# A change to a kernel

A Trainium2 kernel in raw Bass. Each change is traced through the code before it is run; then its result is given, and at the end why.

## The inputs

From the reference program:

~~~python
D_MODEL = 1024
BATCH = 1
SEQ = 256
DEPTH = 1
DEC_BATCH = 8
DEC_SEQ = 1
PAST_LEN = 2048
PAGE_SIZE = 128
D_MIX = D_MODEL
DA = D_MIX // 2
H_A = 8
BH = DA // H_A
DB = D_MIX - DA
H_B = 4
DV = DB // H_B
DK = DV // 2
GATE_RANK = 16
GATE_TAU = 16.0
GLA_CHUNK = 64
CONV_W = 4
C_RG = 8.0
IN_COLS = 2 * DA + 2 * H_B * DK + 2 * DB + GATE_RANK
N_EXPERTS = 32
TOP_K = 4
D_FF = D_MODEL
SWIGLU_ALPHA = 1.702
SWIGLU_LIMIT = 7.0
MOE_BLOCK = 128
N_META = 16
EPS = 1e-6
kernel_name = 'hymba_rglru_gla_moe_step'
_drawn_inputs = setup_inputs
def setup_inputs(seed: int = 0) -> dict:
    key = jax.random.key(seed)
    ks = iter(jax.random.split(key, 40))
    nrm = lambda shape, scale: scale * jax.random.normal(next(ks), shape, jnp.float32)
    a_base = jax.random.uniform(next(ks), (DEPTH, DA), jnp.float32, 0.9, 0.999) ** (1.0 / C_RG)
    lam = jnp.log(a_base) - jnp.log1p(-a_base)
    return {
        'x_prompt': nrm((BATCH, SEQ, D_MODEL), 1.0),
        'x_sample': nrm((DEC_BATCH, DEC_SEQ, D_MODEL), 1.0),
        'state_conv': nrm((DEPTH, DEC_BATCH, CONV_W - 1, DA), 1.0),
        'state_lru': nrm((DEPTH, DEC_BATCH, DA), 0.5),
        'state_gla': nrm((DEPTH, DEC_BATCH, H_B, DK, DV), 0.5),
        'meta': nrm((N_META, D_MODEL), 1.0),
        'g_mix': 1.0 + nrm((DEPTH, D_MODEL), 0.02),
        'w_in': nrm((DEPTH, D_MODEL, IN_COLS), D_MODEL ** -0.5),
        'conv_w': nrm((DEPTH, CONV_W, DA), CONV_W ** -0.5),
        'conv_b': nrm((DEPTH, DA), 0.02),
        'w_rg_a': nrm((DEPTH, H_A, BH, BH), BH ** -0.5),
        'b_rg_a': nrm((DEPTH, DA), 0.02),
        'w_rg_x': nrm((DEPTH, H_A, BH, BH), BH ** -0.5),
        'b_rg_x': nrm((DEPTH, DA), 0.02),
        'lam': lam,
        'gn_a': 1.0 + nrm((DEPTH, DA), 0.02),
        'w_gate_up': nrm((DEPTH, GATE_RANK, H_B * DK), GATE_RANK ** -0.5),
        'b_gate': nrm((DEPTH, H_B * DK), 0.1),
        'gn_b': 1.0 + nrm((DEPTH, DV), 0.02),
        'w_out': nrm((DEPTH, D_MIX, D_MODEL), D_MIX ** -0.5),
        'g_ffn': 1.0 + nrm((DEPTH, D_MODEL), 0.02),
        'w_router': nrm((DEPTH, D_MODEL, N_EXPERTS), D_MODEL ** -0.5),
        'b_router': nrm((DEPTH, N_EXPERTS), 0.01),
        'w_gu': nrm((DEPTH, N_EXPERTS, D_MODEL, 2 * D_FF), D_MODEL ** -0.5),
        'b_gu': nrm((DEPTH, N_EXPERTS, 2 * D_FF), 0.02),
        'w_down': nrm((DEPTH, N_EXPERTS, D_FF, D_MODEL), D_FF ** -0.5),
        'b_down': nrm((DEPTH, N_EXPERTS, D_MODEL), 0.02),
        'g_final': 1.0 + nrm((D_MODEL,), 0.02),
    }
def setup_inputs(seed=0):
    import zlib
    import numpy as np
    out = dict(_drawn_inputs(seed))
    spreads = {}
    factors = {'b_rg_a': 5.676, 'b_rg_x': 4.087, 'b_gu': 6.325, 'b_down': 7.29, 'g_final': 3.073}
    for name, (base, spread) in spreads.items():
        noise = np.random.default_rng([zlib.crc32(name.encode()), seed]).standard_normal(out[name].shape)
        drawn = base * np.exp(spread * noise) if base else spread * noise
        out[name] = __import__('jax').numpy.asarray(drawn.astype(out[name].dtype))
    for name, factor in factors.items():
        out[name] = (out[name] * factor).astype(out[name].dtype)
    return out
~~~

## The kernel

This version passes the check below. Parts that the changes do not touch are left out, as marked.

~~~python
import concourse.bass as bass
from concourse import mybir
from contextlib import ExitStack
def hybrid_layer_kernel(nc, A, O):
    fp32 = mybir.dt.float32
    i32 = mybir.dt.int32
    ALU = mybir.AluOpType
    ACT = mybir.ActivationFunctionType
    AX = mybir.AxisListType
    P = 128
    NM = A["meta"].shape[0]
    SEQ, D = A["x_prompt"].shape[1:]
    NB = A["x_sample"].shape[0]
    TP = NM + SEQ
    NT = TP + NB
# ... lines 16 to 19 left out
    EPS = 1e-6
# ... lines 21 to 24 left out
    KD = D // P
    MA = DA // P
    HP = HB // 2
    TC = 3
    TL = NT - 2 * P
# ... lines 30 to 33 left out
    S = 64
# ... lines 35 to 40 left out
    BIAS = 2
    DN = list(range(8, 12))
# ... lines 43 to 45 left out
    with ctx:
        sems = {}
        def sem(name):
            if name not in sems:
                sems[name] = ctx.enter_context(nc.semaphore(name))
            return sems[name]
# ... lines 52 to 56 left out
        yacc = sb(ctx, "yacc", [P, TC, D])
# ... lines 58 to 64 left out
        small = sb(ctx, "small", [P, 112])
# ... lines 66 to 94 left out
        u2 = region(17888, TC, D)
# ... lines 96 to 103 left out
        GT = region(23392, TC * P)
# ... lines 105 to 111 left out
        ps = ctx.enter_context(nc.psum_tensor("ps", [P, 8, 512], fp32))
# ... lines 113 to 159 left out
        sq_act = first.cut(D)
        sq_dve = first.cut(D)
# ... lines 162 to 181 left out
        T3 = early.ap[:, 1808:1808 + MA * NT].rearrange("p (m n) -> p m n", m=MA)
        eS = small[:, 24:24 + HP * NB].rearrange("p (a b) -> p a b", a=HP)
        eb = small[:, 56:56 + HP * (NCH + 1)].rearrange("p (a c) -> p a c", a=HP)
        eps = small[:, 110:111]
        ssq, rstd = small[:, 0:3], small[:, 4:7]
        nsp8, la0, la1, la2 = (small[:, 8 + 4 * n:12 + 4 * n] for n in range(4))
        WA = flat(tt)[:, 0:MA * P].rearrange("p (m n) -> p m n", m=MA)
        WX = flat(tt)[:, MA * P:2 * MA * P].rearrange("p (m n) -> p m n", m=MA)
        bgr = spread[32:96, :]
# ... lines 191 to 196 stand in the diff
        gfin_last = spread[:, W4 + P:2 * W4 + P]
        gfin = gff
        junk = u2[:, 0, :]
        yS_end = xr
        GT_end = xT.rearrange("p q h s -> p (q h s)")[:, 0:TC * P]
        actT_end = guS[:, 0:KD * S].rearrange("p (k s) -> p k s", k=KD)
        chunks = [(0, NM)] + [(NM + CH * c, CH) for c in range(NCH)]
        rows_of = [P, P, TL]
        nth_half = {(2, 0): 1, (0, 0): 2, (0, 1): 3, (1, 0): 4, (1, 1): 5, (1, 2): 6}
# ... lines 206 to 209 left out
        TURNED = {"keys": 1, "lead keys": 2, "rows": 3, "sampled": 4}
        KV = {"rows of lead and samples": 3, "keys": 5, "sample values": 6, "values": 7}
        sampled = ps[:, 6, :].rearrange("p (a b s) -> p a s b", a=HP, b=NB)
        x = A["x_prompt"]
# ... lines 214 to 234 left out
        def end_half(p):
            return pair_of(NE - 1, GU[(p - 8) // 2])[:, 2048 * (p % 2):2048 * (p % 2) + 2048]
        def e_of(i):
            return i if isinstance(i, int) else i % NE
        def by_tile(ap):
            return ap.rearrange("a (r c) -> (a r) c", c=P)
        first_params = [(pin[G_MIX:G_MIX + KD, :], by_tile(A["g_mix"])), (pin[LAM:LAM + MA, :], by_tile(A["lam"]))]
        more_params = [(pin[CONV_W:CONV_W + 4 * MA, :], by_tile(A["conv_w"][0])), (pin[BGATE:BGATE + HP, :], by_tile(A["b_gate"])),
                       (cst[0:24, :], A["state_conv"][0].rearrange("b j n -> (b j) n")), (cst[24:32, :], A["state_lru"][0])]
# ... lines 244 to 249 stand in the diff
                sp.dma_start(dst, src).then_inc(sem(name), 16)
            load(yacc[0:NM, 0, :], A["meta"], "x0_in")
            load(yacc[NM:P, 0, :], x[0, 0:P - NM, :], "x0_in")
            load(yacc[:, 1, :], x[0, P - NM:2 * P - NM, :], "x1_in")
            sp.wait_ge(sem("zero_ready"), 2)
            load(yacc[0:TP - 2 * P, 2, :], x[0, 2 * P - NM:SEQ, :], "x2_in")
            load(yacc[TP - 2 * P:TL, 2, :], A["x_sample"][:, 0, :], "x2_in")
            win = A["w_in"][0].rearrange("(k p) n -> p k n", p=P)
            sp.wait_ge(sem("zero_ready"), 3)
            load(wxa, win[:, :, 0:512], "in_xa")
            load(wlr[:, :, 0:GR], win[:, :, 2560:2576], "in_lr")
            for g in range(4):
                load(gup[32 * g:32 * g + GR, :], A["w_gate_up"][0], "gup_in")
            load(wqk, win[:, :, 2 * DA:2 * DA + 512], "in_qk")
            load(wv[:, 0], win[:, :, 1536:2048], "in_v")
            load(wya, win[:, :, 512:1024], "in_ya")
            load(wg, win[:, :, 2048:2560], "in_g")
            load(raw[:, 0:2, :], A["w_gu"][0, 0, 0:4 * P, :].rearrange("(p k) n -> p k n", p=P)[:, 0:2, :], "piece_in0")
            sp.wait_ge(sem("proj_done"), QK_TILES[-1] + 1)
            load(wout, A["w_out"][0].rearrange("(k p) n -> p k n", p=P), "wout_in")
            sp.wait_ge(sem("v_done"), 3)
            for b in range(NB):
                load(S0[:, b], A["state_gla"][0, b].rearrange("(a h) k v -> (h k) a v", h=2), "s0_in")
            sp.wait_ge(sem("kv_ready"), KV["sample values"])
            load(v_rows, vs[0:NB, :], "v_out")
            sp.wait_ge(sem("v_out"), 16)
            for h in range(2):
                for a in range(HP):
                    load(Sn[64 * h:64 * h + 64, :, a, :], v_rows[:, (2 * a + h) * DV:(2 * a + h + 1) * DV].unsqueeze(0).broadcast_to([64, NB, DV]), "v_spread")
            sp.wait_ge(sem("sample_state"), 1)
            for b in range(NB):
                sp.dma_start(O["gla_s"][0, b].rearrange("(a h) k v -> (h k) a v", h=2), Sn[:, b]).then_inc(sem("out_mix"), 16)
            sp.wait_ge(sem("gla_state"), NCH + 1)
            sp.dma_start(O["gla_p"][0, 0].rearrange("(a h) k v -> (h k) a v", h=2), Sg[NCH]).then_inc(sem("out_mix"), 16)
            sp.wait_ge(sem("rows_ready"), 1)
            sp.dma_start(O["conv_p"][0, 0], OS[0:3, :]).then_inc(sem("out_mix"), 16)
            sp.dma_start(O["conv_s"][0, :, 0:2, :], A["state_conv"][0, :, 1:3, :]).then_inc(sem("out_mix"), 16)
            sp.dma_start(O["conv_s"][0, :, 2, :], OS[3:3 + NB, :]).then_inc(sem("out_mix"), 16)
            sp.dma_start(O["lru_p"][0], OS[3 + NB:4 + NB, :]).then_inc(sem("out_mix"), 16)
            sp.dma_start(O["lru_s"][0], OS[4 + NB:NO, :]).then_inc(sem("out_mix"), 16)
            sp.wait_ge(sem("mix_ready"), 2 * MA)
            load(wr, A["w_router"][0].rearrange("(k p) e -> p k e", p=P), "router_in")
            load(gff, A["g_ffn"].broadcast_to([P, D]), "router_in")
# ... lines 293 to 315 left out
            sp.wait_ge(sem("out_done"), len(nth_half))
# ... lines 317 to 323 left out
            def down_ahead(i, e):
                for p in DOWN:
                    landed(p, i - 1)
                    sp.wait_ge(sem("used2" if p < DN[2] else "used4"), i)
# ... lines 328 to 336 left out
            def ahead(e):
# ... lines 338 to 344 left out
                sp.wait_ge(sem("used6" if e == 2 else "used11"), 1 if e == 2 else e - 2)
# ... lines 346 to 365 left out
            ahead(2)
            for e in range(QUADS[0], SPLIT):
                fours_ahead(e)
            sp.wait_ge(sem("flag_ready"), 1)
            over = sp.value_load(flag[0:1, 0:1], min_val=0, max_val=1)
            with sp.If(over):
                with sp.Fori(0, EXTRA // 3) as g:
                    for f in range(3):
                        in_turn(g * 3 + (SPLIT + f), SPLIT + f)
# ... lines 375 to 398 stand in the diff
            body(BIAS)
            if after_bias is not None:
                after_bias()
            with eng.Fori(BIAS + 1, SPLIT) as i:
                body(i)
            eng.wait_ge(sem("flag_ready"), 1)
            over = eng.value_load(flag[0:1, 0:1], min_val=0, max_val=1)
            with eng.If(over):
                with eng.Fori(SPLIT, SPLIT + EXTRA) as i:
                    body(i)
            more = over * EXTRA
            with eng.Fori(SPLIT, NE - 1) as i:
                body(i + more)
            finish(more + (NE - 1))
        PAIR = (6, 4, 2)
# ... lines 414 to 417 left out
        def _(pool):
# ... lines 419 to 436 left out
            for m in range(MA):
                for h in range(2):
                    r = slice(64 * h, 64 * h + 64)
                    pool.dma_start(WA[r, m, 64 * h:64 * h + 64], A["w_rg_a"][0, 2 * m + h]).then_inc(sem("wrg_in"), 16)
                    pool.dma_start(WX[r, m, 64 * h:64 * h + 64], A["w_rg_x"][0, 2 * m + h]).then_inc(sem("wrg_in"), 16)
# ... lines 442 to 444 left out
            for j in range(4):
                weight = pv[:, CONV_W + 4 * j:CONV_W + 4 * j + MA].unsqueeze(2).broadcast_to([P, MA, NB])
                pool.tensor_tensor(taps_s[:, j], past[:, :, j, :] if j < 3 else proj[:, 8:12, TP:NT], weight, ALU.mult).then_inc(sem("xc_sampled"), 1)
            pool.wait_ge(sem("xc_sampled"), 4)
            pool.tensor_tensor(taps_s[:, 0], taps_s[:, 0], taps_s[:, 1], ALU.add).then_inc(sem("xc_sampled"), 1)
            pool.tensor_tensor(taps_s[:, 2], taps_s[:, 2], taps_s[:, 3], ALU.add).then_inc(sem("xc_sampled"), 1)
            pool.wait_ge(sem("xc_sampled"), 6)
            pool.tensor_tensor(taps_s[:, 0], taps_s[:, 0], pv[:, CONV_B:CONV_B + MA].unsqueeze(2).broadcast_to([P, MA, NB]), ALU.add).then_inc(sem("xc_sampled"), 1)
            pool.wait_ge(sem("xc_sampled"), 7)
            pool.tensor_tensor(xc[:, :, TP:NT], taps_s[:, 0], taps_s[:, 2], ALU.add).then_inc(sem("xc_sampled"), 1)
            pool.wait_ge(sem("shifted"), 1)
            pool.memset(tri, 1.0).then_inc(sem("pool_own"), 1)
# ... lines 457 to 462 stand in the diff
            def link(ins):
                chain[0] += 1
                ins.then_inc(sem("act_chain"), 1)
                act.wait_ge(sem("act_chain"), chain[0])
            def fetch(params, name):
                for dst, src in params:
                    act.dma_start(dst, src).then_inc(sem(name), 16)
            def square_x(c, out):
                act.activation(out, yacc[:, c, :], ACT.Square, accum_out=ssq[:, c:c + 1]).then_inc(sem("sq_x"), 1)
            def root_x(c):
                act.activation(rstd[:, c:c + 1], ssq[:, c:c + 1], ACT.Sqrt, scale=1.0 / D, bias=eps).then_inc(sem("std_x"), 1)
            fetch(first_params, "first_par_in")
            act.wait_ge(sem("zero_ready"), 1)
            link(act.activation(small[:, 7:8], eps, ACT.Sqrt))
# ... lines 477 to 488 left out
            act.activation(rbc[:, 0:P], ps[:, 5, 280:280 + P], ACT.Copy).then_inc(sem("rbc_ready"), 1)
            act.activation(rbc[:, P:NT], ps[:, 4, 280:280 + NT - P], ACT.Copy).then_inc(sem("rbc_ready"), 1)
            act.wait_ge(sem("lam_abs"), 1)
            act.activation(la1, la0, ACT.Exp, scale=-1.0).then_inc(sem("lam_exp"), 1)
# ... lines 493 to 496 left out
            take(0, ACT.Copy)
            act.wait_ge(sem("z_abs"), 1)
            link(act.activation(bc, bc, ACT.Exp, scale=-1.0))
            act.activation(bc, bc, ACT.Ln, bias=1.0).then_inc(sem("z_log"), 1)
            take(1, ACT.Copy)
            take(2, ACT.Copy)
            act.wait_ge(sem("shifted"), 1)
            act.activation(eb, bc[:, :, NM - 1:TP:CH], ACT.Exp).then_inc(sem("decays"), 1)
            act.activation(eS, bc[:, :, TP:NT], ACT.Exp).then_inc(sem("decays"), 1)
            act.activation(qE[:, 0], bc, ACT.Exp).then_inc(sem("decays"), 1)
            act.activation(qI[:, :, 0:TP], ta[:, :, 0:TP], ACT.Exp).then_inc(sem("decays"), 1)
# ... lines 508 to 515 left out
            for m in range(MA):
                act.wait_ge(sem("rg_done"), 2 * m + 1)
                act.activation(rr[:, m, :], ps[:, rg_bank(m, 0), 0:NT], ACT.Sigmoid, bias=pv[:, BRA + m:BRA + m + 1]).then_inc(sem("rg_sig"), 1)
                act.wait_ge(sem("rg_done"), 2 * m + 2)
                act.activation(ii[:, m, :], ps[:, rg_bank(m, 1), 0:NT], ACT.Sigmoid, bias=pv[:, BRX + m:BRX + m + 1]).then_inc(sem("rg_sig"), 1)
# ... lines 521 to 524 left out
            act.activation(T2, T2, ACT.Exp, scale=-0.5).then_inc(sem("a_ready"), 1)
            act.activation(tt, tt, ACT.Sqrt, scale=2.0).then_inc(sem("om_root"), 1)
            for p in range(2):
                act.wait_ge(sem("v_done"), p + 1)
                act.activation(VT[:, p, :], ps[:, 4 + p, :], ACT.Copy).then_inc(sem("kv_ready"), 1)
            act.wait_ge(sem("v_done"), 3)
            act.activation(vx, ps[:, 6, :], ACT.Copy).then_inc(sem("kv_ready"), 1)
            act.wait_ge(sem("turned"), TURNED["keys"])
            act.activation(KT.rearrange("p a n -> p (a n)"), ps[:, 0, :], ACT.Copy).then_inc(sem("kv_ready"), 1)
            act.wait_ge(sem("turned"), TURNED["lead keys"])
            act.activation(KTm[0:NM, :], ps[0:NM, 1, 0:HB * DK], ACT.Copy).then_inc(sem("kv_ready"), 1)
            act.wait_ge(sem("v_folded"), 1)
            act.activation(vs[0:NB, :], ps[32:32 + NB, 7, :], ACT.Copy).then_inc(sem("kv_ready"), 1)
            act.activation(VTm[0:NM, :], ps[0:NM, 7, :], ACT.Copy).then_inc(sem("kv_ready"), 1)
# ... lines 539 to 542 left out
            for r in range(2):
                act.activation(tt[:, :, NM:TP].rearrange("p h (q r t) -> p r q h t", q=2, r=2)[:, r],
                               ps[:, 2 + r, :].rearrange("p (q h t) -> p q h t", q=2, h=HB), ACT.Square).then_inc(sem("o_sq"), 1)
            act.activation(tt[:, :, 0:NM], ps[:, 1, 0:HB * NM].rearrange("p (h t) -> p h t", h=HB), ACT.Square).then_inc(sem("o_sq"), 1)
            take(YA_TILES[2], ACT.Gelu_apprx_tanh)
            act.wait_ge(sem("o_done"), 1)
            act.activation(soT, ps[:, 0, :], ACT.Copy).then_inc(sem("so_ready"), 1)
            take(YA_TILES[3], ACT.Gelu_apprx_tanh)
            act.wait_ge(sem("turned"), TURNED["sampled"])
            for a in range(HP):
                act.activation(tt[:, 2 * a:2 * a + 2, TP:NT], sampled[:, a, 0:2, :], ACT.Square).then_inc(sem("o_sq"), 1)
            act.wait_ge(sem("norm_sum"), 1)
            act.activation(T3, ps[:, 0:4, 0:NT], ACT.Ln, scale=1.0 / DV, bias=eps).then_inc(sem("log_b"), 1)
            act.wait_ge(sem("norm_sum"), 2)
            act.activation(aa[:, 0, :], ps[:, 7, 0:NT], ACT.Ln, scale=1.0 / DA, bias=eps).then_inc(sem("log_b"), 1)
            act.wait_ge(sem("log_b"), 2)
            act.activation(T3, T3, ACT.Exp, scale=-0.5).then_inc(sem("rstd_ab"), 1)
            act.activation(aa[:, 0, :], aa[:, 0, :], ACT.Exp, scale=-0.5).then_inc(sem("rstd_ab"), 1)
            for t in G_TILES:
                take(t, ACT.Silu)
            act.wait_ge(sem("out_done"), nth_half[2, 0])
            for w in range(4):
                act.activation(spread[0:TL, 256 * w:256 * w + 256], ps[32 * w:32 * w + TL, 4, 0:256], ACT.Copy).then_inc(sem("spread_ready"), 1)
            def root(c):
                act.activation(rstd[:, c:c + 1], ssq[:, c:c + 1], ACT.Sqrt, scale=1.0 / D, bias=eps).then_inc(sem("std_h"), 1)
            def square(c, n):
                act.wait_ge(sem("h_ready"), nth_half[c, n])
# ... lines 570 to 573 left out
                act.activation(junk_row, yacc[:, c, cols], ACT.Square, accum_out=total).then_inc(sem("sq_h"), 1)
            def evacuate(c, q, bank):
                act.wait_ge(sem("h_turned"), nth_half[c, q])
                k0, k1 = PARTS[c, q]
                act.activation(hT[:, k0:k1, c * P:(c + 1) * P], ps[:, bank, 0:(k1 - k0) * P].rearrange("p (k t) -> p k t", t=P), ACT.Copy).then_inc(sem("hT_ready"), 1)
            act.wait_ge(sem("h_ready"), nth_half[2, 0])
            act.wait_ge(sem("out_mix"), 16 * (1 + NB + 5))
            act.activation(u2[:, 2, :], yacc[:, 2, :], ACT.Square, accum_out=ssq[:, 2:3]).then_inc(sem("sq_h"), 1)
            act.wait_ge(sem("sq_h"), nth_half[2, 0])
            root(2)
            square(0, 0)
            act.wait_ge(sem("h_turned"), nth_half[2, 0])
            act.activation(hT[:, :, 2 * P:NT], ps[:, 5, 0:KD * TL].rearrange("p (k t) -> p k t", k=KD), ACT.Copy).then_inc(sem("hT_ready"), 1)
# ... lines 587 to 600 left out
            act.activation(u2[:, 1, :], u2[:, 1, :], ACT.Copy, scale=rstd[:, 1:2]).then_inc(sem("u2_ready"), 1)
            act.wait_ge(sem("lg_shift"), 1)
            act.activation(em, em, ACT.Exp).then_inc(sem("lg_exp"), 1)
            def gathered_rows(n):
# ... lines 605 to 607 left out
                act.activation(xr[:, :], ps[:, 5, :], ACT.Copy).then_inc(sem("xr_ready"), 1)
            def turned_rows(n):
# ... lines 610 to 612 left out
                act.activation(xT[:, :, :, :].rearrange("p q h s -> p (q h s)"), ps[:, 5, :], ACT.Copy).then_inc(sem("xT_ready"), 1)
# ... lines 614 to 616 left out
            act.activation(bguT[:, :, :], ps[:, 3, :].rearrange("p (f e) -> p f e", f=NF), ACT.Copy).then_inc(sem("bgu_ready"), 1)
            act.wait_ge(sem("last_clear"), 1)
            for w in range(4):
                act.activation(last_rows[32 * w:32 * w + TL, :], yacc[0:TL, 2, W4 * w:W4 * w + W4], ACT.Copy).then_inc(sem("last_ready"), 1)
            def after_bias():
                act.wait_ge(sem("gd_turned"), 1)
                for n in range(2):
                    act.activation(GTd[S * n:S * n + NE, :], ps[0:NE, 7, 0:TC * P], ACT.Copy).then_inc(sem("gd_ready"), 1)
            def body(i):
                do_j, do_m = lags(i)
                if do_j:
                    act.wait_ge(sem("clipped"), i)
                    act.wait_ge(sem("product"), i)
                    act.activation(hS[:, 0, :], hS[:, 0, :], ACT.Sigmoid, scale=ALPHA).then_inc(sem("sig_ready"), 1)
# ... lines 631 to 635 left out
                if do_j:
                    act.wait_ge(sem("gt_turned"), i)
                    act.activation(GT[:, :], ps[:, 6, 0:TC * P], ACT.Copy).then_inc(sem("GT_ready"), 1)
            def gu_rows(i):
                act.wait_ge(sem("used6"), i + 1)
                if not isinstance(i, int) or i >= 1:
                    act.wait_ge(sem("gu_turned"), i)
                act.activation(guS[:, :].rearrange("p (a n) -> p a n", a=2), ps[:, 0:2, :], ACT.Copy).then_inc(sem("guS_ready"), 1)
            def down_rows(i):
                act.wait_ge(sem("used11"), i)
                if not isinstance(i, int) or i >= 2:
                    act.wait_ge(sem("scattered"), TC * (i - 1))
                act.activation(yS[:, :], ps[:, 4, :], ACT.Copy).then_inc(sem("yS_ready"), 1)
            def finish(n):
                act.wait_ge(sem("clipped"), n)
# ... lines 651 to 683 stand in the diff
            chain = [0]
            def link(*many):
                for ins in many:
                    chain[0] += 1
                    ins.then_inc(sem("dve_chain"), 1)
                dve.wait_ge(sem("dve_chain"), chain[0])
            dve.memset(eps, EPS).then_inc(sem("zero_ready"), 1)
            dve.memset(yacc[:, 2, :], 0.0).then_inc(sem("zero_ready"), 1)
            dve.memset(low_rank[:, :], 0.0).then_inc(sem("zero_ready"), 1)
# ... lines 693 to 695 left out
            dve.memset(seg[:, TP:NT], 0.0).then_inc(sem("seg_ready"), 1)
            dve.wait_ge(sem("ident_ready"), 1)
            dve.tensor_reduce(out=fold[:, :], in_=ident[:, :].rearrange("p (g j) -> p j g", g=4), axis=AX.X, op=ALU.add).then_inc(sem("fold_ready"), 1)
            def scale_x(c, nth):
                dve.wait_ge(sem("std_x"), nth)
                link(dve.reciprocal(rstd[:, c:c + 1], rstd[:, c:c + 1]))
                dve.tensor_scalar(diag[:, c, :], ident[:, :], rstd[:, c:c + 1], None, ALU.mult).then_inc(sem("diag_ready"), 1)
            dve.wait_ge(sem("x1_in"), 16)
            dve.scalar_tensor_tensor(out=sq_dve, in0=yacc[:, 1, :], scalar=1.0, in1=yacc[:, 1, :], op0=ALU.mult, op1=ALU.mult,
                                     accum_out=ssq[:, 1:2]).then_inc(sem("sq1_x"), 1)
# ... lines 706 to 712 left out
            dve.scalar_tensor_tensor(out=la0, in0=lam, scalar=-1.0, in1=lam, op0=ALU.mult, op1=ALU.max).then_inc(sem("lam_abs"), 1)
# ... lines 714 to 718 left out
            link(dve.tensor_scalar(la0, la1, 2.0, None, ALU.add))
            link(dve.reciprocal(la0, la0))
            link(dve.tensor_tensor(la0, la0, la1, ALU.mult))
            link(dve.tensor_tensor(la1, la0, la0, ALU.mult))
            link(dve.tensor_scalar(la2, la1, 1.0 / 19, 1.0 / 17, ALU.mult, ALU.add))
# ... lines 724 to 745 left out
            dve.memset(uX[:, :, NM + NB:32], 0.0).then_inc(sem("uX_ready"), 1)
            dve.tensor_copy(uX[:, :, 0:NM], uT[:, :, 0:NM]).then_inc(sem("uX_ready"), 1)
            dve.tensor_copy(uX[:, :, NM:NM + NB], uT[:, :, TP:NT]).then_inc(sem("uX_ready"), 1)
# ... lines 749 to 758 left out
            dve.tensor_scalar(ta[:, :, 0:TP], ta[:, :, 0:TP], CLAMP, None, ALU.min).then_inc(sem("shifted"), 1)
# ... lines 760 to 776 left out
            dve.tensor_copy(xp[:, :, 3:3 + TP], xa[:, :, 0:TP]).then_inc(sem("xp_ready"), 1)
# ... lines 778 to 801 left out
            dve.tensor_tensor(kD, kD, qk[1][:, :, 0:TP], ALU.mult).then_inc(sem("qk_ready"), 1)
            dve.tensor_tensor(kIl, kIl, qk[1][:, :, 0:NM], ALU.mult).then_inc(sem("qk_ready"), 1)
# ... lines 804 to 822 left out
            for half in range(2):
                dve.tensor_tensor(PTm[0:NM, half:HB:2, :], ps[0:NM, 2 + half, 128:128 + HP * NM].rearrange("p (a t) -> p a t", a=HP),
                                  cm[0:NM, 0:NM].unsqueeze(1).broadcast_to([NM, HP, NM]), ALU.mult).then_inc(sem("masked"), 1)
            for p in range(2):
                dve.wait_ge(sem("scored"), p + 1)
                for half in range(2):
                    dve.tensor_tensor(PT[:, p, half:HB:2, :], ps[:, 2 - 2 * p + half, 0:128].rearrange("p (a t) -> p a t", a=HP),
                                      cm[:, :].unsqueeze(1).broadcast_to([P, HP, CH]), ALU.mult).then_inc(sem("masked"), 1)
# ... lines 831 to 860 left out
            dve.tensor_scalar(on[:, :, 0:NM], ps[:, 1, 0:HB * NM].rearrange("p (h t) -> p h t", h=HB), gain, None, ALU.mult).then_inc(sem("on_ready"), 1)
            dve.wait_ge(sem("turned"), TURNED["rows"])
# ... lines 863 to 867 left out
            for a in range(HP):
                dve.tensor_scalar(on[:, 2 * a:2 * a + 2, TP:NT], sampled[:, a, 0:2, :], gain, None, ALU.mult).then_inc(sem("on_ready"), 1)
# ... lines 870 to 880 left out
            dve.tensor_tensor(wr, wr, pv[:, G_FFN:G_FFN + KD].unsqueeze(2).broadcast_to([P, KD, NE]), ALU.mult).then_inc(sem("wr_ready"), 1)
            link(dve.memset(lg, 0.0), dve.memset(top, 0.0), dve.memset(mk, 0.0), dve.memset(pos[:, :, :], 0.0))
            def add_h(c, n):
                dve.wait_ge(sem("out_done"), nth_half[c, n])
                k0, k1 = PARTS[c, n]
                dst = yacc[:, c, k0 * P:k1 * P]
                dve.tensor_tensor(dst, ps[:, OUT_BANK[c, n], 0:(k1 - k0) * P], dst, ALU.add).then_inc(sem("h_ready"), 1)
# ... lines 888 to 890 left out
            def normalised(c):
                dve.wait_ge(sem("std_h"), nth_chunk[c])
# ... lines 893 to 909 left out
            dve.tensor_tensor(yacc[0:TL, 2, :], spread[0:TL, :], yacc[0:TL, 2, :], ALU.add).then_inc(sem("h_ready"), 1)
# ... lines 911 to 913 left out
            dve.wait_ge(sem("sq_h"), nth_half[0, 1])
            dve.tensor_tensor(ssq[:, 0:1], halves[:, 0, 0:1], halves[:, 1, 0:1], ALU.add).then_inc(sem("var_h"), 1)
# ... lines 916 to 919 left out
            dve.wait_ge(sem("h_ready"), nth_half[1, 1])
            link(gained(0, 6))
            choose(0, 1)
            dve.wait_ge(sem("sq_h"), nth_half[1, 1])
# ... lines 924 to 927 left out
            dve.tensor_tensor(sel[:, 0:TC:2, :], slot_no[:, 0:S].unsqueeze(1).broadcast_to([P, 2, S]),
                              pos[:, 0:TC:2, 0:1].broadcast_to([P, 2, S]), ALU.is_equal).then_inc(sem("sel_first"), 1)
            add_h(1, 2)
            dve.wait_ge(sem("h_ready"), nth_half[1, 2])
            gained(6, 8).then_inc(sem("rstd_last"), 1)
            dve.wait_ge(sem("sq_h"), nth_half[1, 2])
            dve.tensor_tensor(ssq[:, 1:2], ssq[:, 1:2], halves[:, 0, TC:TC + 1], ALU.add).then_inc(sem("var_h"), 1)
            dve.wait_ge(sem("std_h"), nth_chunk[1])
            dve.reciprocal(rstd[:, 1:2], rstd[:, 1:2]).then_inc(sem("rstd_last"), 1)
# ... lines 937 to 940 left out
            dve.tensor_tensor(sel[:, 1, :], slot_no[:, 0:S], pos[:, 1, 0:1].broadcast_to([P, S]), ALU.is_equal).then_inc(sem("sel_ready"), 1)
            dve.tensor_tensor(em, lg, top[:, :, 0:1].broadcast_to([P, TC, NE]), ALU.subtract).then_inc(sem("lg_shift"), 1)
# ... lines 943 to 950 left out
            dve.tensor_tensor(em, em, ssq.unsqueeze(2).broadcast_to([P, TC, NE]), ALU.mult).then_inc(sem("gates_ready"), 1)
            dve.wait_ge(sem("gates_ready"), 1)
            dve.tensor_copy(gate[:, :, :], em).then_inc(sem("gates_ready"), 1)
            def one_hot(n):
                if not isinstance(n, int) or n >= 1:
                    dve.wait_ge(sem("gathered"), n)
                dve.tensor_tensor(sel[:, :, :], slot_no[:, 0:S].unsqueeze(1).broadcast_to([P, TC, S]),
                                  pos[:, :, bass.ds(n, 1)].broadcast_to([P, TC, S]), ALU.is_equal).then_inc(sem("sel_ready"), 1)
# ... lines 959 to 961 left out
            dve.tensor_scalar(flag[:, :], la0[:, 0:1], float(S), None, ALU.is_gt).then_inc(sem("flag_ready"), 1)
            dve.wait_ge(sem("bgu_turned"), 2)
            dve.memset(last_rows, 0.0).then_inc(sem("last_clear"), 1)
            for r in range(4):
                dve.tensor_reduce(out=same_row[:, 32 * r:32 * r + 32], in_=ident[:, :].rearrange("p (g j) -> p j g", g=4), axis=AX.X, op=ALU.add).then_inc(sem("same_ready"), 1)
            def act_of(i):
                turned = ps[:, 2:4, :].rearrange("p a (k t s) -> p t (a k) s", k=4, t=2)
                dve.wait_ge(sem("gu_turned"), i)
                for n in range(2):
                    dve.tensor_tensor(hS[:, n, :].rearrange("p (k s) -> p k s", k=8), turned[:, n],
                                      bguT[:, 8 * n:8 * n + 8, bass.ds(e_of(i - 1), 1)].broadcast_to([P, 8, S]), ALU.add).then_inc(sem("biased"), 1)
# ... lines 973 to 977 left out
                dve.scalar_tensor_tensor(out=hS[:, 1, :], in0=hS[:, 1, :], scalar=1.0, in1=hS[:, 0, :], op0=ALU.add, op1=ALU.mult).then_inc(sem("product"), 1)
            def weigh(i):
                if not isinstance(i, int) or i >= 2:
                    dve.wait_ge(sem("gt_turned"), i - 1)
                for c in range(TC):
                    dve.tensor_scalar(Gm[:, c, :], slot_no[:, :], pos[:, c, bass.ds(i - 1, 1)], gate[:, c, bass.ds(e_of(i - 1), 1)],
                                      ALU.is_equal, ALU.mult).then_inc(sem("gm_ready"), 1)
            def act_done(i, out):
                dve.wait_ge(sem("product"), i)
                dve.wait_ge(sem("sig_ready"), i)
                dve.tensor_tensor(out.rearrange("p k s -> p (k s)"), hS[:, 1, :], hS[:, 0, :], ALU.mult).then_inc(sem("act_ready"), 1)
            def collect(c):
                if c == 2:
                    dve.wait_ge(sem("last_ready"), 4)
                    dve.tensor_tensor(last_rows, ps[:, PAIR[2], 0:W4], last_rows, ALU.add).then_inc(sem("added"), 1)
                    return
                dst = yacc[:, c, :].rearrange("p (a n) -> p a n", a=2)
                dve.tensor_tensor(dst, ps[:, PAIR[c]:PAIR[c] + 2, :], dst, ALU.add).then_inc(sem("added"), 1)
            def body(i):
                do_j, do_m = lags(i)
                if do_j:
                    act_of(i)
                    weigh(i)
                    if do_m:
                        dve.wait_ge(sem("used11"), i - 1)
                    act_done(i, actT[:, :, :])
                if do_m:
                    for c in range(TC):
                        dve.wait_ge(sem("scattered"), TC * (i - 2) + c + 1)
                        collect(c)
                one_hot(i + 2)
            def finish(n):
                act_of(n)
                weigh(n)
                dve.wait_ge(sem("used11"), n - 1)
                act_done(n, actT[:, :, :])
                for c in range(TC):
# ... lines 1015 to 1035 stand in the diff
            def turn_x(c):
                r = rows_of[c]
                for k in range(KD):
                    last = pe.transpose(ps[:, k, c * P:c * P + r], yacc[0:r, c, k * P:(k + 1) * P], ident[0:r, 0:r])
                last.then_inc(sem("front_turned"), 1)
            def spread_root(c, out):
                return pe.matmul(out, ones[0:rows_of[c], :], diag[0:rows_of[c], c, 0:rows_of[c]], start=True, stop=True)
            pe.wait_ge(sem("ident_ready"), 1)
            pe.wait_ge(sem("x0_in"), 32)
# ... lines 1045 to 1054 left out
            spread_root(2, ps[:, 4, 280 + P:280 + P + TL])
# ... lines 1056 to 1120 left out
            pe.wait_ge(sem("kv_ready"), KV["rows of lead and samples"])
            pe.wait_ge(sem("fold_ready"), 1)
            pe.matmul(ps[0:NM, 7, :], fold[:, 0:NM], vx, start=True, stop=True)
            pe.matmul(ps[32:32 + NB, 7, :], fold[:, NM:NM + NB], vx, start=True, stop=True).then_inc(sem("v_folded"), 1)
# ... lines 1125 to 1128 left out
            for q in range(2):
                if q == 1:
                    pe.wait_ge(sem("kv_ready"), KV["keys"])
                for i in range(NSB):
                    for a in range(HP):
                        for r in range(2):
                            t0 = (2 * q + r) * CH
                            for half in range(2):
                                rows = slice(64 * half, 64 * half + 64)
# ... lines 1138 to 1144 left out
            for c in range(NCH + 1):
                r, q = (c - 1) % 2, (c - 1) // 2
                rows = slice(0, NM) if c == 0 else slice(64 * r, 64 * r + 64)
# ... lines 1148 to 1156 left out
            for q in range(2):
                for a in range(HP):
# ... lines 1159 to 1161 left out
                    for half in range(2):
                        for r in range(2):
                            h, rows = 2 * a + half, slice(64 * r, 64 * r + 64)
# ... lines 1165 to 1245 left out
            pe.wait_ge(sem("hT_ready"), nth_half[0, 1])
# ... lines 1247 to 1255 left out
            pe.wait_ge(sem("hT_ready"), nth_half[1, 1])
# ... lines 1257 to 1262 left out
            def turn_bgu(half):
                rows = slice(32 + 32 * half, 64 + 32 * half)
# ... lines 1265 to 1272 left out
            pe.wait_ge(sem("hT_ready"), nth_half[1, 2])
# ... lines 1274 to 1315 left out
            def dn(i, e, p, acts, bank):
                if e == NE:
                    pe.wait_ge(sem("end_in_a" if p < DN[2] else "end_in_b"), 32)
                    weights = end_half(p)
                else:
                    pe.wait_ge(sem(f"piece_in{p - p % 2}"), 16 * (i - 1) + 16)
                    weights = down_of(e - 1, p)[:, 2048 * (p % 2):2048 * (p % 2) + 2048]
                for q in range(2):
                    k = 2 * (p - 8) + q
                    for w in range(2):
                        col = q * 1024 + w * 512
                        last = pe.matmul(ps[S * w:S * w + S, bank, :], acts[:, k, :], weights[:, col:col + 512], start=(k == 0), stop=(k == KD - 1))
                last.then_inc(sem(f"used{p}"), 1)
# ... lines 1329 to 1334 left out
            def spread_rows(weights, values, start, stop, biases=False, order=range(TC)):
                for c in order:
                    if c == 2:
                        if biases:
                            spread_last(GTd, bdn, NE, True, False)
                        spread_last(weights, values, S, start, stop).then_inc(sem("scattered"), 1)
# ... lines 1341 to 1346 left out
                    last.then_inc(sem("scattered"), 1)
            def scatter(i, e):
                pe.wait_ge(sem("yS_ready"), i - 1)
                pe.wait_ge(sem("GT_ready"), i - 1)
# ... lines 1351 to 1355 left out
            def turn_weights(i, bank):
                pe.wait_ge(sem("gm_ready"), TC * i)
                for c in range(TC):
                    last = pe.transpose(ps[:, bank, c * P:(c + 1) * P], Gm[:, c, :], ident[:, :])
                last.then_inc(sem("gt_turned"), 1)
# ... lines 1361 to 1369 left out
            def body(i, e):
# ... lines 1371 to 1379 left out
                if do_m:
                    pe.wait_ge(sem("added"), TC * (i - 2) + 2)
                gather(i + 1)
                gu(i, e, 6, 8)
                if do_j:
                    pe.wait_ge(sem("act_ready"), i)
                    if do_m:
                        pe.wait_ge(sem("added"), TC * (i - 1))
                    for p in DN:
                        dn(i, e, p, actT, 4)
                turn_rows(i + 1)
                if do_j:
                    turn_weights(i, 6)
                if e == BIAS:
# ... lines 1394 to 1396 left out
                turn_gu(i)
            def finish(n, e):
                pe.wait_ge(sem("xT_ready"), n + 1)
                pe.wait_ge(sem("guS_ready"), n)
                gu(n, e, 0, 4)
                scatter(n, e)
                gu(n, e, 4, 8)
                pe.wait_ge(sem("act_ready"), n)
# ... lines 1405 to 1428 stand in the diff
            with pe.Fori(0, (SPLIT - BIAS - 2) // 3) as g:
                for f in range(3):
                    body(g * 3 + (BIAS + 2 + f), BIAS + 2 + f)
            pe.wait_ge(sem("flag_ready"), 1)
            over = pe.value_load(flag[0:1, 0:1], min_val=0, max_val=1)
            with pe.If(over):
                with pe.Fori(0, EXTRA // 3) as g:
                    for f in range(3):
                        body(g * 3 + (SPLIT + f), SPLIT + f)
# ... lines 1438 to 1442 left out
_INS = ["x_prompt", "x_sample", "state_conv", "state_lru", "state_gla", "meta", "g_mix", "w_in", "conv_w", "conv_b",
        "w_rg_a", "b_rg_a", "w_rg_x", "b_rg_x", "lam", "gn_a", "w_gate_up", "b_gate", "gn_b", "w_out", "g_ffn",
        "w_router", "b_router", "w_gu", "b_gu", "w_down", "b_down", "g_final"]
_OUTS = [("y_p", (1, 256, 1024)), ("y_s", (8, 1, 1024)), ("conv_p", (1, 1, 3, 512)), ("lru_p", (1, 1, 512)),
# ... lines 1447 to 1462 left out
~~~

## The check

Each version is built for the chip and then run in the instruction-level simulator with its race detector on. The run must end, and the outputs must be finite and agree with the reference within bounds. A version can fail by a data race, a semaphore race, a deadlock, NaN or inf, wrong values, a read of memory that it has not written, or a refusal by the build. The simulator fills memory that was never written with NaN and refuses most reads of bytes that still belong to an earlier tile. The race detector takes semaphore waits and drains, with what follows from them, as order. Queue order serves between TensorE's matmuls and transposes, except in the row-tile case below; on another engine it does not order a compute instruction's write after an earlier compute instruction's read, whatever the distance. It also counts as data races, when nothing orders them, two engines on one PSUM bank and 32-partition quadrant, reads included; two matmuls from different row tiles of one tiling mode into one bank and quadrant; and two Pool instructions in which different Q7 cores both read or both write the same 16 partitions, the cores being counted from each operand's start partition. A wait on an engine's compute instruction covers its earlier compute instructions. Most reads of SBUF or PSUM bytes last written under another tensor's name are refused, padding included.

## Change 1, to the kernel above

~~~diff
--- before.py
+++ after.py
@@ -191,6 +191,8 @@
         bdn = gff[:, 0:512]
         GTd = region(21984, 4 * TC * NE)[:, 0:TC * P]
         W4 = D // 4
+        HALF = D // 2
+        last_gained = u2[:, 2, 512:512 + W4]
         ORDER_END = (0, 2, 1)
         last_rows = spread[:, 0:W4]
         same_row = spread[:, W4:W4 + P]
@@ -244,6 +246,8 @@
         last_params = [(pin[CONV_B:CONV_B + MA, :], by_tile(A["conv_b"])), (pin[BRA:BRA + MA, :], by_tile(A["b_rg_a"])),
                        (pin[BRX:BRX + MA, :], by_tile(A["b_rg_x"])), (pin[GNA:GNA + MA, :], by_tile(A["gn_a"])),
                        (pin[GNB:GNB + 1, :], A["gn_b"]), (pin[G_FFN:G_FFN + KD, :], by_tile(A["g_ffn"]))]
+        def sample_rows(eng, w, name):
+            eng.dma_start(O["y_s"][:, 0, W4 * w:W4 * w + W4], last_rows[32 * w + TP - 2 * P:32 * w + TL, :]).then_inc(sem(name), 16)
         @block.sync
         def _(sp):
             def load(dst, src, name):
@@ -375,24 +379,25 @@
             more = over * EXTRA
             for e in range(SPLIT, NE):
                 fours_behind_rows(more + e, e)
-            sp.wait_ge(sem("scattered"), TC * (BIAS - 1))
-            load(gfin, A["g_final"].rearrange("(a n) -> a n", a=1).broadcast_to([P, D]), "gfin_in")
-            for w in range(4):
-                load(gfin_last[32 * w:32 * w + 32, :], A["g_final"][W4 * w:W4 * w + W4].rearrange("(a n) -> a n", a=1).broadcast_to([32, W4]), "gfin_in")
             n = more + (NE - 1)
             for p in DN:
                 sp.wait_ge(sem("used0" if p < DN[2] else "used2"), n + 1)
                 r = (p - 8) // 2 * 4 * P
                 load(end_half(p).rearrange("p (k n) -> p k n", k=2),
                      A["w_down"][0, bass.ds(e_of(n), 1), r:r + 4 * P, :].rearrange("e (p k) n -> p (e k) n", p=P)[:, 2 * (p % 2):2 * (p % 2) + 2, :], "end_in_a" if p < DN[2] else "end_in_b")
+            sp.wait_ge(sem("scattered"), TC * (BIAS + 1))
+            load(gfin, A["g_final"].rearrange("(a n) -> a n", a=1).broadcast_to([P, D]), "gfin_in")
+            for w in range(4):
+                load(gfin_last[32 * w:32 * w + 32, :], A["g_final"][W4 * w:W4 * w + W4].rearrange("(a n) -> a n", a=1).broadcast_to([32, W4]), "gfin_in")
             sp.wait_ge(sem("y_ready"), 1)
             sp.dma_start(O["y_p"][0, 0:P - NM, :], yacc[NM:P, 0, :]).then_inc(sem("out_y"), 16)
-            sp.wait_ge(sem("y_ready"), 2)
-            for w in range(4):
-                sp.dma_start(O["y_p"][0, 2 * P - NM:SEQ, W4 * w:W4 * w + W4], last_rows[32 * w:32 * w + TP - 2 * P, :]).then_inc(sem("out_y"), 16)
-            sp.wait_ge(sem("y_ready"), 3)
-            sp.dma_start(O["y_p"][0, P - NM:2 * P - NM, :], yacc[:, 1, :]).then_inc(sem("out_y"), 16)
-            sp.wait_ge(sem("out_y"), 16 * 6)
+            sp.wait_ge(sem("pool_own"), 3)
+            sample_rows(sp, 0, "out_ys")
+            for n in range(2):
+                sp.wait_ge(sem("y_ready"), 2 + n)
+                sp.dma_start(O["y_p"][0, P - NM:2 * P - NM, HALF * n:HALF * n + HALF], yacc[:, 1, HALF * n:HALF * n + HALF]).then_inc(sem("out_y"), 16)
+            sp.wait_ge(sem("out_y"), 16 * 3)
+            sp.wait_ge(sem("out_ys"), 16 * 5)
         def passes(eng, body, finish, after_bias=None):
             body(0)
             body(1)
@@ -457,6 +462,16 @@
             pool.wait_ge(sem("pool_own"), 1)
             pool.affine_select(out=tri, in_=tri, compare_op=ALU.is_ge, fill=0.0, base=-1,
                                pattern=[[1, P]], channel_multiplier=-1).then_inc(sem("tri_ready"), 1)
+            pool.wait_ge(sem("gfin_in"), 16 * 5)
+            pool.wait_ge(sem("last_parts"), 1)
+            pool.tensor_tensor(last_gained, last_rows, gfin_last, ALU.mult).then_inc(sem("pool_own"), 1)
+            pool.wait_ge(sem("pool_own"), 2)
+            pool.wait_ge(sem("root_turned"), 3)
+            pool.tensor_tensor(last_rows, last_gained, rstd[:, 2:3].broadcast_to([P, W4]), ALU.mult).then_inc(sem("pool_own"), 1)
+            pool.wait_ge(sem("pool_own"), 3)
+            for w in range(1, 4):
+                sample_rows(pool, w, "out_pool")
+            pool.wait_ge(sem("out_pool"), 48)
         @block.scalar
         def _(act):
             chain = [0]
@@ -651,33 +666,33 @@
                 act.wait_ge(sem("product"), n)
                 act.activation(hS[:, 0, :], hS[:, 0, :], ACT.Sigmoid, scale=ALPHA).then_inc(sem("sig_ready"), 1)
                 gu_rows(n)
+                act.wait_ge(sem("gt_turned"), n)
+                act.activation(GT[:, :], ps[:, 6, 0:TC * P], ACT.Copy).then_inc(sem("GT_ready"), 1)
                 act.wait_ge(sem("clipped"), n + 1)
                 act.wait_ge(sem("product"), n + 1)
                 act.activation(hS[:, 0, :], hS[:, 0, :], ACT.Sigmoid, scale=ALPHA).then_inc(sem("sig_ready"), 1)
-                link(act.activation(small[:, 7:8], eps, ACT.Sqrt))
                 down_rows(n)
-                act.wait_ge(sem("gt_turned"), n)
-                act.activation(GT[:, :], ps[:, 6, 0:TC * P], ACT.Copy).then_inc(sem("GT_ready"), 1)
                 act.wait_ge(sem("gt_turned"), n + 1)
                 act.activation(GT_end, ps[:, 1, 0:TC * P], ACT.Copy).then_inc(sem("GT_ready"), 1)
+                link(act.activation(small[:, 7:8], eps, ACT.Sqrt))
                 act.wait_ge(sem("used11"), n + 1)
                 act.activation(yS_end[:, :], ps[:, 0, :], ACT.Copy).then_inc(sem("yS_ready"), 1)
                 act.wait_ge(sem("added"), TC * n + 1)
                 act.activation(junk, yacc[:, 0, :], ACT.Square, accum_out=ssq[:, 0:1]).then_inc(sem("sq_h"), 1)
-                act.wait_ge(sem("added"), TC * n + 2)
-                act.activation(u2[:, 2, 0:W4], last_rows, ACT.Square, accum_out=ssq[:, 2:3]).then_inc(sem("sq_h"), 1)
                 act.wait_ge(sem("sq_h"), len(nth_half) + 1)
                 act.activation(rstd[:, 0:1], ssq[:, 0:1], ACT.Sqrt, scale=1.0 / D, bias=eps).then_inc(sem("std_h"), 1)
+                act.wait_ge(sem("added"), TC * n + 3)
+                act.activation(u2[:, 1, 0:HALF], yacc[:, 1, 0:HALF], ACT.Square, accum_out=ssq[:, 1:2]).then_inc(sem("sq_h"), 1)
                 act.wait_ge(sem("last_sum"), 1)
                 act.activation(rstd[:, 2:3], ps[:, 1, 0:1], ACT.Sqrt, scale=1.0 / D, bias=eps).then_inc(sem("std_h"), 1)
-                act.wait_ge(sem("added"), TC * n + 3)
-                act.activation(u2[:, 1, :], yacc[:, 1, :], ACT.Square, accum_out=ssq[:, 1:2]).then_inc(sem("sq_h"), 1)
+                act.wait_ge(sem("added"), TC * n + 4)
+                act.activation(u2[:, 1, HALF:D], yacc[:, 1, HALF:D], ACT.Square, accum_out=la0[:, 1:2]).then_inc(sem("sq_h"), 1)
+                act.wait_ge(sem("root_turned"), 2)
                 act.wait_ge(sem("sq_h"), len(nth_half) + 3)
-                act.activation(rstd[:, 1:2], ssq[:, 1:2], ACT.Sqrt, scale=1.0 / D, bias=eps).then_inc(sem("std_h"), 1)
-                act.wait_ge(sem("y_ready"), 2)
+                act.activation(rstd[:, 1:2], la0[:, 1:2], ACT.Sqrt, scale=1.0 / D, bias=la0[:, 2:3]).then_inc(sem("std_h"), 1)
+                act.wait_ge(sem("pool_own"), 3)
                 for w in range(4):
-                    act.dma_start(O["y_s"][:, 0, W4 * w:W4 * w + W4], last_rows[32 * w + TP - 2 * P:32 * w + TL, :]).then_inc(sem("out_ys"), 16)
-                act.wait_ge(sem("out_ys"), 64)
+                    act.dma_start(O["y_p"][0, 2 * P - NM:SEQ, W4 * w:W4 * w + W4], last_rows[32 * w:32 * w + TP - 2 * P, :]).then_inc(sem("out_ys"), 16)
             passes(act, body, finish, after_bias)
         @block.vector
         def _(dve):
@@ -1015,21 +1030,36 @@
                     dve.wait_ge(sem("scattered"), TC * (n - 2) + c + 1)
                     collect(c)
                 act_of(n + 1)
+                weigh(n + 1)
                 act_done(n + 1, actT_end)
-                weigh(n + 1)
                 for c in range(TC):
                     dve.wait_ge(sem("scattered"), TC * (n - 1) + c + 1)
                     collect(c)
-                for q, c in enumerate(ORDER_END):
-                    dve.wait_ge(sem("scattered"), TC * n + q + 1)
-                    collect(c)
+                dve.wait_ge(sem("scattered"), TC * n + 1)
+                collect(0)
+                dve.wait_ge(sem("scattered"), TC * n + 2)
+                collect(2)
+                dve.wait_ge(sem("added"), TC * n + 2)
+                dve.scalar_tensor_tensor(out=u2[:, 2, 0:W4], in0=last_rows, scalar=1.0, in1=last_rows, op0=ALU.mult, op1=ALU.mult,
+                                         accum_out=ssq[:, 2:3]).then_inc(sem("last_parts"), 1)
+                dve.wait_ge(sem("scattered"), TC * n + 3)
+                for a in range(2):
+                    half = yacc[:, 1, HALF * a:HALF * a + HALF]
+                    dve.tensor_tensor(half, ps[:, PAIR[1] + a, :], half, ALU.add).then_inc(sem("added"), 1)
                 dve.wait_ge(sem("gfin_in"), 16 * 5)
-                for q, c in enumerate(ORDER_END):
-                    rows = last_rows if c == 2 else yacc[:, c, :]
-                    dve.wait_ge(sem("std_h"), TC + q + 1)
-                    link(dve.reciprocal(rstd[:, c:c + 1], rstd[:, c:c + 1]))
-                    dve.scalar_tensor_tensor(out=rows, in0=rows, scalar=rstd[:, c:c + 1], in1=gfin_last if c == 2 else gfin,
-                                             op0=ALU.mult, op1=ALU.mult).then_inc(sem("y_ready"), 1)
+                dve.wait_ge(sem("std_h"), TC + 1)
+                dve.reciprocal(rstd[:, 0:1], rstd[:, 0:1]).then_inc(sem("root_turned"), 1)
+                dve.wait_ge(sem("sq_h"), len(nth_half) + 2)
+                dve.tensor_scalar(la0[:, 2:3], ssq[:, 1:2], 1.0 / D, EPS, ALU.mult, ALU.add).then_inc(sem("root_turned"), 1)
+                dve.wait_ge(sem("std_h"), TC + 2)
+                dve.reciprocal(rstd[:, 2:3], rstd[:, 2:3]).then_inc(sem("root_turned"), 1)
+                dve.wait_ge(sem("root_turned"), 1)
+                dve.scalar_tensor_tensor(out=yacc[:, 0, :], in0=yacc[:, 0, :], scalar=rstd[:, 0:1], in1=gfin, op0=ALU.mult, op1=ALU.mult).then_inc(sem("y_ready"), 1)
+                dve.wait_ge(sem("std_h"), TC + 3)
+                link(dve.reciprocal(rstd[:, 1:2], rstd[:, 1:2]))
+                for a in range(2):
+                    half = yacc[:, 1, HALF * a:HALF * a + HALF]
+                    dve.scalar_tensor_tensor(out=half, in0=half, scalar=rstd[:, 1:2], in1=gfin[:, HALF * a:HALF * a + HALF], op0=ALU.mult, op1=ALU.mult).then_inc(sem("y_ready"), 1)
             passes(dve, body, finish)
         @block.tensor
         def _(pe):
@@ -1405,24 +1435,25 @@
                 pe.wait_ge(sem("added"), TC * (n - 1))
                 dn(n, e, DN[0], actT, 4)
                 turn_gu(n)
+                turn_weights(n, 6)
                 for p in DN[1:]:
                     dn(n, e, p, actT, 4)
-                turn_weights(n, 6)
+                pe.wait_ge(sem("act_ready"), n + 1)
+                for p in DN[:2]:
+                    dn(n + 1, e + 1, p, actT_end, 0)
+                turn_weights(n + 1, 1)
                 pe.wait_ge(sem("yS_ready"), n)
                 pe.wait_ge(sem("GT_ready"), n)
                 pe.wait_ge(sem("biased"), 2 * n + 2)
                 spread_rows(GT, yS, True, True)
-                pe.wait_ge(sem("act_ready"), n + 1)
-                for p in DN:
+                for p in DN[2:]:
                     dn(n + 1, e + 1, p, actT_end, 0)
-                    if p == DN[1]:
-                        turn_weights(n + 1, 1)
                 pe.wait_ge(sem("added"), TC * n)
                 pe.wait_ge(sem("yS_ready"), n + 1)
                 pe.wait_ge(sem("GT_ready"), n + 1)
                 spread_rows(GT_end, yS_end, True, True, order=ORDER_END)
                 pe.wait_ge(sem("same_ready"), 4)
-                pe.wait_ge(sem("sq_h"), len(nth_half) + 2)
+                pe.wait_ge(sem("last_parts"), 1)
                 pe.matmul(ps[:, 1, 0:1], same_row, ssq[:, 2:3], start=True, stop=True).then_inc(sem("last_sum"), 1)
             for e in range(BIAS + 2):
                 body(e, e)
~~~

### Trace

1. Hunks in order.
 - Names: `HALF`=512, `last_gained`=u2[:,2,512:768].
 - `sample_rows`: a y_s DMA of rows 32w+16..32w+24.
 - SP tail: gfin loads move behind the end-weight loads and wait on `scattered` 9; y_p chunk 1 goes out in halves; waits on `pool_own`, `out_y`, `out_ys` change.
 - Pool: two multiplies on `last_rows`, three DMAs, semaphores `last_parts`, `root_turned`, `out_pool`.
 - ACT finish: the GT copy and Sqrt warm-up move; chunk 1 is squared in halves into ssq[:,1] and la0[:,1]; the four DMAs change target.
 - DVE finish: weigh before act_done; square of `last_rows`; split add; reciprocals and scalings rearranged.
 - PE finish: turn_weights(n,6) earlier, dn(n+1) split around spread_rows, `last_parts` wait.

2. Gfin load. gff also holds `bdn`, which the bias scatter of body(BIAS) reads. Body i yields scattered up to 3(i-1), as `collect` waits on TC*(i-2)+c+1, so body(2) ends at 3. The new threshold 9 is later than that, so bdn is free. Could SP stall? The end-weight loads before it need `used0`/`used2` n+1, from gu(n, e, 0, 4) early in PE's finish, and PE needs no gfin there. No cycle.

3. PE/ACT/DVE order in finish. PE: gu(n,0..4), scatter(n), gu(n,4..8), `act_ready` n, `added` 3(n-1), dn(DN[0]), turn_gu(n), turn_weights(n,6). The last needs `gm_ready` 3n from weigh(n), done earlier. Bank 6 was collected, since `added` 3(n-1) covers all of scatter(n). ACT now waits `gt_turned` n before the sigmoid of n+1; the turn depends on guS_ready and gm, both issued before. ACT overwrites GT after `gt_turned` n, which follows scatter(n)'s reads of GT in TensorE order. Closed.

4. DVE: act_of(n+1) needs `gu_turned` n+1; weigh(n+1) needs `gt_turned` n, both already in PE's stream without waiting on act_done(n+1). act_done needs `sig_ready` n+1; ACT reaches it after the GT copy. So `act_ready` n+1 arrives and PE proceeds. ACT's down_rows(n) needs `used11` n from dn(DN[1:]), which PE issues before its new wait. No deadlock.

5. Split dn(n+1). Pieces 8, 9 accumulate in bank 0, then turn_weights(n+1,1) writes bank 1, spread_rows writes banks 6, 7, 4, 5, 2, then pieces 10, 11 finish bank 0. Does anything clear the open group? The Trainium skill's PSUM page limits the clearing to the written bank and quadrants; none of these is bank 0. The two `w` halves are in different quadrants. Is ACT still reading bank 0? gu_rows(n) copied banks 0:2 before turn_gu(n), which consumes guS. ACT's GT_end copy reads bank 1 only. `actT_end` lies over guS, whose readers ended with `gu_turned` n+1. The end weights wait on `end_in_a`/`end_in_b` inside dn. Closed.

6. spread_rows(GT,yS): GT_ready n frees bank 6, yS_ready n bank 4, `biased` 2n+2 bank 2. The later one waits `added` 3n, yS_ready n+1, GT_ready n+1. GT_ready order is n (bank 6), then n+1 (GT_end), matching the counts. GT_end overlays xT, read last by gu(n), before `gt_turned` n+1.

7. `added` counts at the end: collect(0) 3n+1, collect(2) 3n+2, halves 3n+3 and 3n+4. ORDER_END (0,2,1) matches the scattered waits 3n+1, 3n+2, 3n+3. The square of last_rows waits `added` 3n+2, so the same-engine read after write is covered. The halves read banks 4 and 5, PAIR[1]=4. The earlier collect(1) of yacc[:,1] is covered too.

8. Semaphore `sq_h`: base 6; chunk 0 gives 7, half 0 gives 8, half 1 gives 9. ACT waits 7 for rstd0, DVE waits 8 for la0[:,2]=ssq1/D+EPS, ACT waits 9 and `root_turned` 2 for sqrt(la0[:,1]/D + la0[:,2]). The mean over 1024 is correct and EPS enters once. la0 is four columns wide (small 12:16), so columns 1 and 2 are inside; its last earlier use, the flag comparison, precedes the DVE work that ACT has waited on.

9. `std_h`: base 3; rstd0 4, rstd2 5, rstd1 6; DVE waits 4, 5, 6 in that order. Could the circle close? ACT needs `added` 3n+3 for half 0 before `last_sum`; DVE does both half adds before its std_h waits. `last_sum` needs `last_parts` and the spread, both ahead. ACT's `root_turned` 2 needs DVE past std_h 4 and sq_h 8, both issued earlier by ACT. No cycle.

10. Bank 1 again: the last_sum matmul follows PE's GT_ready n+1 wait, after ACT read bank 1. It reads ssq[:,2:3] after `last_parts`. ACT writing ssq[:,1] is another column. Ordered.

11. Pool. `pool_own` is 1 after the tri memset; the waits 2 and 3 match the two multiplies. First multiply: last_rows complete by `last_parts`, gfin_last by gfin_in 80 (five DMAs), which fills all 128 partitions. Its output u2[:,2,512:768] was last read by gathers; `last_parts` follows `scattered` 3n+2, after them in TensorE order. DVE's scratch is columns 0:256 of that row, ACT's are rows 0 and 1: disjoint. Second multiply: rstd[:,2] is the reciprocal by `root_turned` 3, last_rows' DVE reader ended with `last_parts`, and ACT's old square of it is gone. All operands are SBUF, start at partition 0 and keep the same core split, which GpSimd can do.

12. DVE's final scaling: yacc[:,0] is rewritten after std_h 4, which follows ACT's square; `root_turned` 1 covers rstd0. yacc[:,1] is rewritten after std_h 6, behind both squares; `link` covers rstd1. gfin was awaited.

13. Output DMAs. SP: y_ready 1, chunk 0; `pool_own` 3, sample quarter 0; y_ready 2 and 3, halves; out_y 48 = 3 DMAs. out_ys: one from SP plus four from ACT = 80, waited only at the full total. ACT sends rows 32w..32w+16 to y_p 240:256, after `pool_own` 3. Pool sends quarters 1 to 3 and waits 48. Every output byte is written once. Whether the new semaphore names collide with left-out lines does not show in the printed lines.

14. Forecast: no fault found. The riskiest access is Pool's in-place rewrite of `last_rows` from u2 scratch, closed by `last_parts`, `root_turned` 3 and the `pool_own` waits; the split accumulation in bank 0 is closed by bank-local clearing. A pass is expected.

Verdict before the run: it passes the check (chance of passing: 85 in 100).

### Result

The version passed the check. It also gave the right result on a Trainium2 chip.

## Why change 1 passed

A near version failed with a data race:

~~~text
PsumBankConflict: PSUM bank conflict (core 0): Activation READ(ps) and the earlier DVE READ(ps) both use PSUM bank 0, partitions 0-31, and nothing orders them: the earlier instruction is DVE instruction #655 and engine Activation is only synchronized with DVE instructions through #651.
Prior Instruction I-2404 : DVE TensorCopy wait:S[used11]>=R[DVE_tmp_2326] out=[dt.float32@mem_set+47712:[[48368, 128], [1, 256]]] in=[dt.float32@ps_set+256:[[4096, 128], [1, 256]]]  update:S[last_parts]++1
[cut]
~~~

From that version to this one (the hunks that bear on the fault; 5 others are left out):

~~~diff
--- before.py
+++ after.py
@@ -1035,6 +1036,4 @@
                     dve.wait_ge(sem("scattered"), TC * (n - 1) + c + 1)
                     collect(c)
-                dve.wait_ge(sem("used11"), n + 1)
-                dve.tensor_copy(yS_end[:, 256:512], ps[:, 0, 256:512]).then_inc(sem("last_parts"), 1)
                 dve.wait_ge(sem("scattered"), TC * n + 1)
                 collect(0)
@@ -1452,9 +1451,8 @@
                 pe.wait_ge(sem("added"), TC * n)
                 pe.wait_ge(sem("yS_ready"), n + 1)
-                pe.wait_ge(sem("last_parts"), 1)
                 pe.wait_ge(sem("GT_ready"), n + 1)
                 spread_rows(GT_end, yS_end, True, True, order=ORDER_END)
                 pe.wait_ge(sem("same_ready"), 4)
-                pe.wait_ge(sem("last_parts"), 2)
+                pe.wait_ge(sem("last_parts"), 1)
                 pe.matmul(ps[:, 1, 0:1], same_row, ssq[:, 2:3], start=True, stop=True).then_inc(sem("last_sum"), 1)
             for e in range(BIAS + 2):
~~~

The easiest place to break is the evacuation of PSUM bank 0 after the last down matmuls. In this version one engine does it all: `act.activation(yS_end[:, :], ps[:, 0, :], ACT.Copy)`, behind `act.wait_ge(sem("used11"), n + 1)`, and PE's last spread waits on `yS_ready` n + 1.

The near version gave part of that copy to DVE: `dve.tensor_copy(yS_end[:, 256:512], ps[:, 0, 256:512])`, behind `used11` n + 1 alone. ACT's line of that version is not printed; that it kept the other columns, also behind `used11`, is inferred. Nothing ordered the two reads. The message names this pair: Activation READ and DVE READ of bank 0, partitions 0-31, with DVE instruction #655 while Activation is synchronized only through #651. Disjoint columns do not help. The Trainium skill's PSUM page counts reads against reads on one bank and quadrant as a collision and measured it on trn2, so the hazard is real there; no chip run of the near version is shown.

With the DVE copy gone, `last_parts` counts a single event, the square of `last_rows`. Pool's and PE's waits of 1 therefore cover it.

The near version also shared `out_ys` among SP, Pool and ACT. This one gives Pool `out_pool`, waited at 48, and leaves SP 80. The message does not speak of that.

The trace in hindsight. The forecast was right. Steps 5 and 6 decided it only partly: they order the bank 0 writes and the later GT_ready n + 1 and yS_ready n + 1 waits, but no step names ACT's whole-bank copy as the sole reader of bank 0, which is the point the near version broke.

One step is false in a detail. Step 2 puts the bias scatter in body(BIAS). ACT writes `GTd` in `after_bias`, behind the `gd_turned` wait and behind body(BIAS)'s `gt_turned`, which PE reaches only after that body's three scatters have been added. The bias scatter therefore runs in a later body, and a count of 3 would not show it done. The conclusion stands, because the gfin loads follow SP's `used0` and `used2` waits of n + 1, which PE's finish raises after all the bodies. The conclusions of the other steps hold. Recounted: `added` 3n + 3 and 3n + 4, `sq_h` 7, 8, 9, `std_h` 4, 5, 6, `out_ys` 80, `out_y` 48 and `out_pool` 48 all agree with the code.

Steps 2, 5 and 11 leaned on left-out lines for the earlier uses of `bdn`, for `turn_gu`, and for the gathers on u2. Step 13's doubt about colliding semaphore names is settled by the pass.

To carry over. When a change moves or splits a PSUM evacuation, check that no two engines touch one bank and quadrant without an order between them, reads and disjoint columns included; a shared wait on the producer does not order the readers.
